# A change to a kernel

A Trainium2 kernel in raw Bass. Each change is traced through the code before it is run; then its result is given, and at the end why.

## The inputs

From the reference program:

~~~python
D_MODEL = 1024
BATCH = 1
SEQ = 256
DEPTH = 1
HEAD_DIM = 64
A_Q_HEADS = 8
A_KV_HEADS = 2
A_WINDOW = 128
B_GROUPS = ((128, 1), (512, 4), (2048, 16))
B_HEADS_PER_GROUP = 8
A_WIDTH = A_Q_HEADS * HEAD_DIM
B_WIDTH = B_HEADS_PER_GROUP * HEAD_DIM
N_BRANCHES = 2
N_BUCKETS = 32
MAX_DISTANCE = 1024
REL_HEADS = A_Q_HEADS + len(B_GROUPS) * B_HEADS_PER_GROUP
PROJ_SIZES = (A_WIDTH, A_KV_HEADS * HEAD_DIM, A_KV_HEADS * HEAD_DIM,
              len(B_GROUPS) * B_WIDTH, len(B_GROUPS) * B_WIDTH, len(B_GROUPS) * B_WIDTH,
              A_WIDTH, B_WIDTH, N_BRANCHES * D_MODEL)
IN_WIDTH = sum(PROJ_SIZES)
EPS = 1e-6
NEG_INF = -1e30
DEPTH_2 = 2
BRANCH_W = D_MODEL // 2
N_BRANCH = 3
NSA_HEADS = 8
NSA_GROUPS = 2
NSA_HPG = NSA_HEADS // NSA_GROUPS
NSA_DH = BRANCH_W // NSA_HEADS
NSA_KV = NSA_GROUPS * NSA_DH
CMP_BLOCK = 32
CMP_STRIDE = 16
CMP_HIDDEN = 2 * NSA_DH
SEL_BLOCK = 64
SEL_TOPK = 8
WINDOW = 512
Q_BLOCK = 128
RET_HEADS = 4
RET_DK = RET_DV // 2
def setup_inputs(seed=0):
    out = dict(first_inputs(seed))
    for name, value in second_inputs(seed + 1).items():
        if name != "x":
            out[name + "_2"] = value
    return out
def setup_inputs(seed=0):
    import zlib
    import numpy as np
    out = dict(_drawn_inputs(seed))
    spreads = {}
    factors = {'norm_gain': 8.0,
     'q_norm_a': 8.0,
     'k_norm_a': 8.0,
     'q_norm_b': 8.0,
     'k_norm_b': 8.0,
     'sink_a': 8.0,
     'b_merge': 8.0,
     'cmp_pe_k_2': 29.328,
     'ret_gn_2': 23.12,
     'conv_b_2': 162.706,
     'conv_ln_b_2': 51.696,
     'rel_table_2': 8.0,
     'norm_mix_2': 8.0,
     'cmp_w1_k_2': 8.0,
     'cmp_w2_k_2': 8.0,
     'cmp_pe_v_2': 8.0,
     'cmp_w1_v_2': 8.0,
     'cmp_w2_v_2': 8.0,
     'conv_w_2': 5.464,
     'conv_ln_g_2': 50.353,
     'norm_mlp_2': 8.0}
    for name, (base, spread) in spreads.items():
        noise = np.random.default_rng([zlib.crc32(name.encode()), seed]).standard_normal(out[name].shape)
        drawn = base * np.exp(spread * noise) if base else spread * noise
        out[name] = jnp.asarray(drawn.astype(out[name].dtype))
    for name, factor in factors.items():
        out[name] = (out[name] * factor).astype(out[name].dtype)
    return out
~~~

## The kernel

This version passes the check below. Parts that the changes do not touch are left out, as marked.

~~~python
from contextlib import ExitStack
import itertools
import numpy as np
import concourse.bass as bass
from concourse import mybir
F32 = mybir.dt.float32
F32R = mybir.dt.float32r
ALU = mybir.AluOpType
ACT = mybir.ActivationFunctionType
AX = mybir.AxisListType
P = 128
TOKENS, D = 256, 1024
NB = TOKENS // P
KC = D // P
HD = 64
H = 8
HALF = 4 * 512
PAIRS = [0, 4, 1, 5, 2, 6, 3, 7]
SLOTS = 6
HI_SLOTS = 3
EPS = 1e-6
MASKED = -1e30
LAYERS = 2
GROUPS = ((128, 1), (512, 4), (2048, 16))
N_CMP, CMP_STRIDE, CMP_LEN = 15, 16, 32
# ... lines 26 to 28 left out
TOEP = 3 * P
RUN = 2 * P
A_BIAS, B_BIAS = 2 * 3 * P, 5 * P
GELU_C, GELU_A = 0.7978845608028654, 0.044715
PAR_SIZES = dict(mlp=KC, gn=4, ln_g=4, ln_b=4, conv_b=4, conv_w=4 * TAPS, pe=32, w2k=P, w2v=HD)
PAR_AT, PAR = {}, 0
# ... lines 35 to 38 left out
FIRST = 20
FIRST_PANELS = ["qa", "kava", "qb0", "qb1", "qb2", "kb0", "kb1", "kb2", "vb0", "ga", "vb1", "vb2", "gb",
                "mg0", "mg1", "mg2", "mg3", "br00", "br01", "br10", "br11", "wo0", "wo1"]
NORMED = ["qa", "kava", "qb0", "qb1", "qb2", "kb0", "kb1", "kb2"]
# ... lines 43 to 45 left out
FIRST_WIDE = ["vb1", "vb2", "gb", "mg0", "mg1", "mg2", "mg3"]
LAYER_WIDE = ["qkr", "vr", "mg0", "mg1", "mg2", "mg3", "mg4", "mg5"]
# ... lines 48 to 62 left out
FIRST_HALVES = halves_of(FIRST_PANELS, ())
LAYER_HALVES = halves_of(LAYER_PANELS, ())
N_HALVES = len(LAYER_HALVES)
BY_TRANSFER = [f"{p}/1" for p in LAYER_WIDE[2:]]
BY_COLUMNS = ("cb", "ca", "k4", "q", *[f"ff{i}" for i in range(FF_PANELS)])
def transposed(name):
    return [f"{name}{b}" for b in range(NB)]
def by_columns(name):
    return [f"{name}{b}{i}" for i in range(2) for b in range(NB)]
def units_first():
    return [("A", h, 1) for h in PAIRS] + [("B", h, 2) for h in range(H)]
# ... lines 74 to 86 left out
    plan = {(p, s): [] for p in panels for s in range(KC)}
# ... lines 88 to 121 left out
FIRST_PLAN = make_plan(FIRST_WIDE, first_slots())
# ... lines 123 to 127 left out
def plan_tiles(plan, units):
    out = []
    for steps in plan.values():
        for e, u, *g in steps:
            if e == "S":
                out += [score_tile(units[2 * u + i], g[0]) for i in range(2)]
            elif e == "T":
                out += [f"T{units[u][0]}{units[u][1]}{g}" for g in range(units[u][2])]
            elif e in ("R0", "R2"):
                out += [e, f"R{int(e[1]) + 1}"]
            elif e == "g":
                out.append(f"g{u}")
            elif e in ("rot", "oR", "cv", "cz"):
                out += transposed(e)
# ... lines 142 to 149 stand in the diff
def last_half(name, p, halves):
    i = [h for h, _ in halves].index(name)
    return p.startswith("cmpH") or all(q != p for _, q in halves[i + 1:])
def used_before(name, halves):
# ... lines 154 to 159 stand in the diff
        self.before = before or [0] * buffers
        self.at, count = {}, list(self.before)
        start = sum(self.before)
        for i, n in enumerate(names):
# ... lines 164 to 166 left out
        self.after = count
        self.each = [c - b for c, b in zip(count, self.before)]
class Part:
    def __init__(self, tiles, panels, halves, high, names, l):
        self.turns = dict(tile=tiles, panel=panels, half=halves, high=high)
        self.halves = names
        self.l = l
    def turn(self, kind, name):
        t = self.turns[kind]
        b, before = t.at[name]
        return b, before if self.l is None else self.l * t.each[b] + before
# ... lines 178 to 192 left out
    at, end = {}, 0
    for name, size in sizes:
        at[name] = (end, end + size)
        end += size
    return at, end
AREA_1, END_1 = area_map([
    ("kbT", 3072), ("qbT", 3072), ("qaT", 1024), ("kaT", 256), ("va", 256), ("vb", 3072), ("sgb", 1024),
    ("mgt", 4096), ("L", 4 * 1024), ("PT", 2 * 1024), ("E", 2 * 2 * TOEP)])
# ... lines 201 to 206 left out
    at = AREA_2[name][0] + skip
# ... lines 208 to 219 left out
LOW_OF_BRANCH = (AREA_2["yc"], AREA_2["brT_lo"], within("L", 0, 1024))
# ... lines 221 to 226 left out
def block_kernel(nc, a, out):
    ctx = ExitStack()
    with ctx:
        def sb(name, *shape):
            return ctx.enter_context(nc.sbuf_tensor(name, [P, *shape], F32))
        def sem(name):
            return ctx.enter_context(nc.semaphore(name))
# ... lines 234 to 237 left out
        ring, ring_lo = both_types("ring", SLOTS + HI_SLOTS, HALF)
        hT = ctx.enter_context(nc.sbuf_tensor("hT", [P, 2, KC, TOKENS], F32R))
        hT_hi, hT_lo = hT[:, 0], hT[:, 1]
        x = sb("x", NB, D)
        tok = sb("tok", NB, D)
        ident = sb("ident", P)
        rope = sb("rope", NB, 2, HD // 2)
        par = sb("par", PAR)
        first = sb("first", FIRST)
        cw = sb("cw", 4, TAPS)
        fold = sb("fold", 2 * N_CMP)
        lnh = sb("lnh", 3, 4)
        stat = sb("stat", 256)
# ... lines 251 to 253 left out
        panel = [ctx.enter_context(nc.psum_tensor(f"panel{i}", [P, 2, 512], F32)) for i in range(2)]
        heads_out = ctx.enter_context(nc.psum_tensor("heads_out", [P, 2, TOKENS], F32))
# ... lines 256 to 258 left out
        def backwards(start, n, step=1, end=TOEP):
# ... lines 260 to 262 left out
        def one(name):
            if name == "sga":
                return decay[:, :, :].rearrange("p h t -> p (h t)")
            s, e = AREA_1[name]
            return area[:, s:e]
# ... lines 268 to 270 left out
        def parts(name, at, n):
            s = name[0] + at
            return area_r[:, s:s + n]
# ... lines 274 to 293 left out
        coef = stat[:, 190:222].rearrange("p (b u) -> p b u", b=2)
        zero = stat[:, 222:223]
        low = stat[:, 223:224]
        rstd_sq = st(232, 2)
        ss_last = st(238, 2)
# ... lines 299 to 305 stand in the diff
        first_high = sem("high_part_of_first_chunks_ready")
        first_low = sem("low_part_of_first_chunks_ready")
        par_loaded = sem("layer_parameters_loaded")
        bmerge_loaded = sem("merge_bias_loaded")
        gain_loaded = sem("norm_gain_loaded")
        x_high = sem("operand_high_part_ready")
        En_loaded = sem("layer_bias_loaded")
        E_loaded = [sem(f"head_bias{i}_loaded") for i in range(2)]
        E_used = sem("head_bias_used")
        half_loaded = [sem(f"half{i}_loaded") for i in range(SLOTS)]
        half_used = sem("half_used")
        high_ready = sem("high_part_ready")
        low_ready = sem("low_part_ready")
        negated = sem("negated_high_part_ready")
        low_added = [sem(f"low_part_of_slot{i}_added") for i in range(SLOTS)]
# ... lines 321 to 326 left out
        pad_ready = sem("constant_fill_ready")
# ... lines 328 to 391 left out
        part_1 = Part(TILES_1, PANELS_1, HALVES_1, HIGH_1, FIRST_HALVES, None)
        def layer(l):
            return Part(TILES_2, PANELS_2, HALVES_2, HIGH_2, LAYER_HALVES, l)
        def count(part, first_block, each, n):
            return n if part.l is None else part.l * each + (first_block + n)
# ... lines 397 to 402 left out
        def wait_used(eng, part, name):
# ... lines 404 to 408 left out
            else:
                n = used_before(name, part.halves)
                eng.wait_ge(half_used, count(part, PER["half_used"][0], PER["half_used"][1], n + 1))
        def width_of(name):
            return 4 * 280 if name.startswith("vsg") else 4 * 256 if name.startswith("kava") else HALF
        def places(part, n):
            if n < len(part.halves):
                name = part.halves[n][0]
                slot, before = part.turn("half", name)
                return name, slot, before, part.turns["high"].at[name][0]
            name = LAYER_HALVES[n - len(part.halves)][0]
            slot, before = HALVES_2.at[name]
# ... lines 421 to 425 left out
        def round_half(act, part, n):
            if past_end(part, n):
                return
            name, slot, before, hi = places(part, n)
            if n >= HI_SLOTS:
# ... lines 431 to 440 stand in the diff
        def by_transfer(part, n):
            if part.l is None:
                return n >= len(part.halves) and LAYER_HALVES[n - len(part.halves)][0] in BY_TRANSFER
            return LAYER_HALVES[n % N_HALVES][0] in BY_TRANSFER
        def lows_by_vector(part, n):
            if part.l is None:
                return min(n + 1, len(FIRST_HALVES)) + sum(h not in BY_TRANSFER for h, _ in LAYER_HALVES[:max(0, n + 1 - len(FIRST_HALVES))])
            done = sum(h not in BY_TRANSFER for h, _ in LAYER_HALVES[:n + 1]) + sum(h not in BY_TRANSFER for h, _ in LAYER_HALVES[:max(0, n + 1 - N_HALVES)])
            return len(FIRST_HALVES) + part.l * len(BY_VECTOR) + done
        def index_of(part, half):
            return [h for h, _ in part.halves].index(half)
        def round_after(act, part, *used):
            for half in used:
                round_half(act, part, index_of(part, half) + HI_SLOTS)
        def low_half(g, part, n):
            if past_end(part, n):
                return
            name, slot, _, hi = places(part, n)
# ... lines 459 to 474 stand in the diff
            return t[:, 4 * i:4 * i + 4, :].rearrange("p k (i b s) -> p k b i s", b=NB, s=2)[:, :, b]
        def first_branch_parts(t):
            if t == 0:
                return (parts(AREA_1["qaT"], 0, 1024).rearrange("p (c t) -> p c t", c=4),
# ... lines 479 to 485 left out
        def tile_of(eng, part, name):
            return tile[wait_done(eng, tile_done, part, "tile", name)]
        def panel_of(eng, part, name):
            return panel[wait_done(eng, panel_done, part, "panel", name)]
        def tile_sem(part, name):
            return tile_evicted[part.turn("tile", name)[0]]
# ... lines 492 to 504 left out
        def normalise_first(g, p):
# ... lines 506 to 520 left out
            else:
                unit = L[:, 2 * p % 4]
                g.tensor_tensor(unit, unit, c[:, :, 0:1].broadcast_to([P, NB, 2 * TOKENS]), ALU.mult).then_inc(scaled, 1)
        def normalise_layer(g, l, p):
# ... lines 525 to 532 left out
            g.tensor_tensor(spans[:, :, 1:3], c[:, 1].unsqueeze(2).broadcast_to([P, 2, 2]), gate[:, 1].unsqueeze(2).broadcast_to([P, 2, 2]),
                            ALU.mult).then_inc(pool_step, 1)
            g.wait_ge(pool_step, next(pool_steps))
            pair = two("L").rearrange("p (s j t) -> p s j t", s=4, t=P)[:, 2 * p % 4:2 * p % 4 + 2]
# ... lines 537 to 545 stand in the diff
                if i >= SLOTS:
                    wait_used(sp, part, part.halves[i - SLOTS][0])
                w = width_of(name)
                sp.dma_start(ring[:, slot, 0:w], source[:, 0:w]).then_inc(half_loaded[slot], 16)
            def load_first(i):
                name = FIRST_HALVES[i][0]
                load_half(part_1, name, a["w_first"][i])
# ... lines 553 to 559 stand in the diff
            for i in range(SLOTS, 20):
                load_first(i)
            Es = one("E").rearrange("p (s j) -> p s j", s=2)
            def load_bias(n):
                if n >= 2:
                    sp.wait_ge(E_used, n - 1)
                if n < 4:
                    sp.dma_start(Es[:, n % 2, 0:A_BIAS], a["first_bias"][n]).then_inc(E_loaded[n % 2], 16)
                else:
                    sp.dma_start(Es[:, n % 2, 0:B_BIAS], a["second_bias"][n - 4]).then_inc(E_loaded[n % 2], 16)
# ... lines 570 to 619 left out
            for b in range(NB):
                for c, ready in enumerate((result_high, result_ready)):
                    cs = slice(c * 512, (c + 1) * 512)
                    sp.wait_ge(ready, b + 1)
                    sp.dma_start(out.rearrange("(b p) d -> b p d", p=P)[b][:, cs], tok[:, b, cs]).then_inc(stored, 16)
            sp.wait_ge(stored, 64)
            sp.wait_ge(par_loaded, 16 * LAYERS)
            for s in range(SLOTS):
                sp.wait_ge(half_loaded[s], 16 * (HALVES_2.after[s] + (LAYERS - 1) * HALVES_2.each[s]))
        @block.tensor
        def _(pe):
# ... lines 631 to 635 left out
            def panel_for(part, name):
                b, before = part.turn("panel", name)
                if part.l is not None or before:
                    pe.wait_ge(panel_evicted[b], before * 2)
                return panel[b], panel_done[b]
            def wait_evicted(part, name):
                b, before = part.turn("tile", name)
                pe.wait_ge(tile_evicted[b], before + 1)
            def tile_after(part, name, names):
                for n in names:
                    if part.turn("tile", n)[0] != part.turn("tile", name)[0]:
# ... lines 647 to 655 stand in the diff
                    pe.wait_ge(low_ready, lows_by_vector(part, index_of(part, name)))
                return parts_of(part, name)
            def parts_of(part, name):
                return ring_lo[:, SLOTS + part.turn("high", name)[0], :], ring_lo[:, part.turn("half", name)[0], :]
            def both_parts(part, name):
                wait_parts(part, name)
                low, high = part.turn("half", name)[0], SLOTS + part.turn("high", name)[0]
                return ring_lo[:, low:high + 1:high - low, :]
            def rows_out(part, name, of, halves, width=512, plan=None, step=None, ready=None, after={}, by_block=False):
                ps, done = panel_for(part, name)
# ... lines 666 to 677 stand in the diff
                                          stop=False)
                        def low_weights(k, b):
                            return pe.matmul(ps[:, b, 0:width], of[0][:, 4 * i + k, b * P:(b + 1) * P], lo[:, k, :], start=False,
                                             stop=(i == len(halves) - 1 and k == 3))
                        for quarter in range(4):
# ... lines 683 to 685 left out
                            elif quarter == 2:
                                for b in range(NB):
                                    high_weights(3, b)
                                wait_parts(part, half)
                                for b in range(NB):
                                    low_weights(0, b)
                            else:
                                for k in range(1, 4):
                                    for b in range(NB):
                                        mm = low_weights(k, b)
                                mm.then_inc(done if i == len(halves) - 1 else half_used, 1)
# ... lines 697 to 702 left out
                    if by_block and i == len(halves) - 1:
                        wait_parts(part, half)
                        for b in range(NB):
                            for k in range(4):
                                high, low = (t[:, 4 * i + k, b * P:(b + 1) * P] for t in of)
                                pe.matmul(ps[:, b, 0:width], high, hi[:, k, :], start=False, stop=False)
                                pe.matmul(ps[:, b, 0:width], high, lo[:, k, :], start=False, stop=False)
# ... lines 710 to 733 stand in the diff
                    hi, lo = (w.rearrange("p (k n) -> p k n", k=KC) for w in wait_parts(part, f"{name}/{i}"))
                    for m in range(2):
                        cols, to = slice(m * P, (m + 1) * P), ps[:, i, m * TOKENS:(m + 1) * TOKENS]
                        for k in range(KC):
                            pe.matmul(to, hi[:, k, cols], hT_hi[:, k, :], start=(k == 0), stop=False)
                            pe.matmul(to, hi[:, k, cols], hT_lo[:, k, :], start=False, stop=False)
                            mm = pe.matmul(to, lo[:, k, cols], hT_hi[:, k, :], start=False, stop=(k == KC - 1))
                    mm.then_inc(half_used if i == 0 else done, 1)
            def wide_columns_out(part, i, groups=1, before_last=None, after={}):
                n = KC // groups
                for group in range(groups):
                    if group:
                        before_last()
                    for j in range(2):
                        name = f"ff{i}{j}"
                        if group == 0:
                            ps, done = panel_for(part, name)
                        else:
                            b, _ = part.turn("panel", name)
                            ps, done = panel[b], panel_done[b]
                        hi, lo = (w.rearrange("p (k n) -> p k n", k=KC) for w in wait_parts(part, f"ff{i}/{j}"))
# ... lines 755 to 767 left out
            def turn(part, name, source, n=4, rows=P):
                ps, done = tile_for(part, name)
                for i in range(n):
                    mm = pe.transpose(ps[0:rows, i * P:(i + 1) * P], source(i), ident[:, :])
                mm.then_inc(done, 1)
            def turn_columns(part, name, rows, i, ready, base):
                pe.wait_ge(ready, base + (i + 1))
                for b in range(NB):
                    turn(part, f"{name}{b}{i}", lambda c: rows[:, b, (4 * i + c) * P:(4 * i + c + 1) * P])
            def columns_ready(part, name, i):
                for b in range(NB):
                    wait_evicted(part, f"{name}{b}{i}")
            def project_merged(part, branch, of, last_chunk, base):
                rows_out(part, branch, of, [f"{branch}/0"], after={2: lambda: turn_columns(part, "m", tok, 0, merged, base)})
                rows_out(part, "wo0", of_h, two_halves("wo0"), ready=lambda i: columns_ready(part, "m", i),
                         after={2: lambda: turn_columns(part, "m", tok, 1, merged, base)})
# ... lines 784 to 789 left out
            def operand_ready(part, name):
                for b in range(NB):
                    for i in range(2):
                        wait_evicted(part, f"{name}{b}{i}")
# ... lines 794 to 805 stand in the diff
                for b in range(NB):
                    pe.wait_ge(head_normed, NB * n + b + 1)
# ... lines 808 to 815 stand in the diff
            qbT = one("qbT").rearrange("p (g c t) -> p g c t", g=3, c=4)
            kbT = one("kbT").rearrange("p (g c t) -> p g c t", g=3, c=4)
            va = one("va").rearrange("p (b n) -> p b n", b=2)
            vb = one("vb").rearrange("p (g b n) -> p g b n", g=3, b=2)
# ... lines 820 to 822 left out
            def scores_first(p, g):
                pair = units[2 * p:2 * p + 2]
                outs = [tile_for(part, score_tile(unit, g)) for unit in pair]
                mm = [None, None]
                for b in range(NB):
                    bs, to = slice(b * P, (b + 1) * P), slice(b * TOKENS, (b + 1) * TOKENS)
# ... lines 829 to 879 left out
            def outputs_first(p):
# ... lines 881 to 892 left out
                PT = one("PT").rearrange("p (s g b k t) -> p s g b k t", s=2, g=2, b=2, k=2)
# ... lines 894 to 918 left out
            for l in range(LAYERS):
# ... lines 920 to 936 left out
                PR = two("PR").rearrange("p (h n) -> p h n", h=RET_H)
# ... lines 938 to 1004 left out
                def outputs_layer(p):
# ... lines 1006 to 1012 left out
                    PT = two("PT").rearrange("p (s j) -> p s j", s=2)
# ... lines 1014 to 1100 left out
                for c in range(2):
                    rows_out(part, f"down{c}", hidden_parts(), [f"down{c}/{i}" for i in range(FF_PANELS)],
                             ready=lambda i: pe.wait_ge(squared, l * 8 + (i + 1)),
                             after=turn_next_at(part, 0, 8) if c == 1 and l < LAYERS - 1 else {},
                             by_block=c == 1 and l == LAYERS - 1)
        @block.scalar
        def _(act):
            def row_squares(b, n):
                return act.activation(tok[:, b, :], x[:, b, :], ACT.Square, accum_out=ss[:, b:b + 1]).then_inc(squares, 1)
            def evict_next(part, i, b):
                ps = tile_of(act, part, f"n{b}{i}")
                act.activation(hT_hi[:, 4 * i:4 * i + 4, b * P:(b + 1) * P], ps[:, :].rearrange("p (c t) -> p c t", c=4),
                               ACT.Copy).then_inc(x_high, 1)
            def finish_next(part):
                for b in range(NB):
                    act.wait_ge(h_ready, next_ready(part, 1, b))
                    if b:
                        act.wait_ge(squares, 2 + 4 * (0 if part.l is None else part.l + 1) + b)
# ... lines 1119 to 1144 stand in the diff
                p = NORMED[n]
                col = 8 + gain[p]
                for b in range(NB):
                    ps = tile_of(act, part, f"{p}{b}")
# ... lines 1149 to 1159 left out
                    act.activation(to, src, ACT.Identity, scale=first[:, col:col + 1])\
                       .then_inc(tile_sem(part, f"{p}{b}"), 1)
            act.wait_ge(pad_ready, PADS)
# ... lines 1163 to 1179 left out
            def step_first(e, u, g=0):
# ... lines 1181 to 1189 left out
                elif e == "T":
                    kind, h, n = units[u]
                    PT = one("PT").rearrange("p (s g j) -> p s g j", s=2, g=2)[:, u % 2]
# ... lines 1193 to 1264 left out
            for l in range(LAYERS):
# ... lines 1266 to 1293 left out
                def step_layer(e, u, g=0):
# ... lines 1295 to 1307 left out
                    elif e == "T":
                        kind, h, _ = units[u]
                        PT = two("PT").rearrange("p (s j) -> p s j", s=2)[:, u % 2]
# ... lines 1311 to 1429 left out
            for b in range(NB):
                if b:
                    act.wait_ge(squares, 4 * LAYERS + 2 + b)
                act.activation(unused, x[:, b, 0:512], ACT.Square, scale=D ** -0.5, accum_out=ss[:, b:b + 1]).then_inc(squares, 1)
            for b in range(NB):
                act.wait_ge(last_columns, b + 1)
                act.wait_ge(squares, 4 * LAYERS + 4 + b)
                act.activation(unused, x[:, b, 512:D], ACT.Square, scale=D ** -0.5, accum_out=ss_last[:, b:b + 1]).then_inc(squares, 1)
                act.wait_ge(last_root, b + 1)
                act.activation(tok[:, b, 0:512], tok[:, b, 0:512], ACT.Identity, scale=rstd[:, b:b + 1]).then_inc(result_high, 1)
        @block.vector
# ... lines 1441 to 1454 stand in the diff
                for n in range(lows[0], until):
                    low_half(v, part, n)
                lows[0] = until
            def operand_parts(part, tiles, b, i, gain):
                ps = tile_of(v, part, f"{tiles}{b}{i}")
                bs = slice(b * P, (b + 1) * P)
# ... lines 1461 to 1467 left out
                e.then_inc(tile_sem(part, f"{tiles}{b}{i}"), 1)
            def outputs_low_first(i):
                v.wait_ge(y_high, i + 1)
                hi, lo = (t[:, 2 * (i % 2):2 * (i % 2) + 2, :] for t in first_branch_parts(i // 2))
                v.tensor_tensor(lo, outputs_of_first(i).rearrange("p (c t) -> p c t", c=2), hi, ALU.subtract).then_inc(y_low, 1)
# ... lines 1473 to 1478 left out
            def scale_odd(p):
                u = 2 * p + 1
                L = one("L").rearrange("p (s b j) -> p s b j", s=4, b=2)[:, u % 4]
# ... lines 1482 to 1485 left out
            def low_tile(part, name, i, b, scale):
                ps = tile_of(v, part, f"{name}{b}{i}")
                ks, bs = slice(4 * i, 4 * i + 4), slice(b * P, (b + 1) * P)
                if part.l is None:
                    lo, of, hi = sorted_columns(hT_lo, i, b), ps[:, :].rearrange("p (c i s) -> p c i s", c=4, s=2), sorted_columns(hT_hi, i, b)
                else:
                    lo, of, hi = hT_lo[:, ks, bs], ps[:, :].rearrange("p (c t) -> p c t", c=4), hT_hi[:, ks, bs]
                v.scalar_tensor_tensor(lo, of, scale, hi, ALU.mult, ALU.subtract).then_inc(tile_sem(part, f"{name}{b}{i}"), 1)
            def merged_low(part, i, base):
# ... lines 1495 to 1517 stand in the diff
            staged = tok[:, :, :].rearrange("p b (s n) -> p b s n", s=2)
            units = units_first()
            Es = one("E").rearrange("p (s j) -> p s j", s=2)
            def bias_of(u):
                return u // 2 if u < H else u - 4
            def logits_group(u, g):
                kind, h, n = units[u]
                L = one("L").rearrange("p (s b j) -> p s b j", s=4, b=2)[:, u % 4]
# ... lines 1526 to 1533 left out
                for b in range(NB):
                    init = first[:, 12 + h:13 + h] if kind == "A" else low
                    if g == 0:
                        at = backwards(P * (1 - b), TOKENS, end=TOEP * (1 + (u % 2 if kind == "A" else 0)))
# ... lines 1538 to 1657 left out
            def add_columns(part, name, c, scale=None, split=False, ready=None):
                ps = panel_of(v, part, name)
                cs = slice(c * 512, (c + 1) * 512)
                for b in range(NB):
                    if scale is None:
                        v.tensor_tensor(x[:, b, cs], x[:, b, cs], ps[:, b, :], ALU.add).then_inc(panel_sem(part, name), 1)
# ... lines 1664 to 1669 left out
                    if ready:
                        v.drain().then_inc(ready, 1)
                v.drain().then_inc(x_updated, 1)
            def gain_columns(part, c, b):
                cs = slice(c * 512, (c + 1) * 512)
                v.tensor_tensor(tok[:, b, cs], x[:, b, cs], two("gain")[:, cs], ALU.mult).then_inc(h_ready, 1)
# ... lines 1676 to 1682 stand in the diff
                                    ALU.subtract).then_inc(tile_sem(part, f"n{b}{c}"), 1)
            def finish():
                last = layer(LAYERS - 1)
                gain = two("gain")
# ... lines 1687 to 1700 left out
                for b in range(NB):
                    v.wait_ge(last_root, b + 1)
                    v.tensor_scalar(tok[:, b, 512:D], tok[:, b, 512:D], rstd[:, b:b + 1], None, ALU.mult).then_inc(result_ready, 1)
# ... lines 1704 to 2151 left out
    at = np.arange(P)[:, None] + np.arange(P)[None, :]
# ... lines 2153 to 2160 left out
    first = np.stack(tiles((1, 0, -1), P, 1, 0), 2).reshape(2, H // 2, P, 3 * P).transpose(1, 2, 0, 3).reshape(H // 2, P, A_BIAS)
# ... lines 2162 to 2173 left out
    half = HD // 2
# ... lines 2175 to 2188 left out
def pack(inputs):
# ... lines 2190 to 2200 left out
        cs = slice(512 * c, 512 * c + 512)
# ... lines 2202 to 2204 left out
    halves = {p: chunks(c) for p, c in cols.items()}
    w_first = np.stack([pad_half(halves[p][int(n.split("/")[1])]) for n, p in FIRST_HALVES])
    w_layers, par = [], []
    for l in range(LAYERS):
        w = f["w_in_2"][l]
        at = dict(kc=512, vc=640, ks=768, vs=896, kw=1024, vw=1152)
# ... lines 2211 to 2229 left out
        halves = {p: column_chunks(c) if p in BY_COLUMNS else chunks(c) for p, c in cols.items()}
# ... lines 2231 to 2237 left out
        par.append(np.concatenate(
            [by_partition(f["norm_mlp_2"][l]), by_partition(f["ret_gn_2"][l]),
             by_partition(f["conv_ln_g_2"][l]), by_partition(f["conv_ln_b_2"][l]), by_partition(f["conv_b_2"][l]),
             f["conv_w_2"][l].T.reshape(4, P, TAPS).transpose(1, 0, 2).reshape(P, 4 * TAPS), *pe,
             f["cmp_w2_k_2"][l], f["cmp_w2_k_2"][l], f["cmp_w2_v_2"][l]], 1))
    w_layers += [np.zeros((P, HALF), np.float32)] * SLOTS
# ... lines 2244 to 2251 stand in the diff
        decay=decay_table(), rope=rope_table())
def kernel(**inputs):
    import concourse.bacc as bacc
    from concourse.bass_utils import run_bass_kernel_spmd
# ... lines 2256 to 2265 left out
~~~

## The check

Each version is built for the chip and then run in the instruction-level simulator with its race detector on. The run must end, and the outputs must be finite and agree with the reference within bounds. A version can fail by a data race, a semaphore race, a deadlock, NaN or inf, wrong values, a read of memory that it has not written, or a refusal by the build. The simulator fills memory that was never written with NaN and refuses most reads of bytes that still belong to an earlier tile.

## Change 1, to the kernel above

~~~diff
--- before.py
+++ after.py
@@ -142,8 +142,7 @@
             elif e not in ("V", "O", "E", "N", "X", "h", "cmpN", "ro0", "ro1"):
                 out.append(e)
     return out
-FIRST_TILES = (by_columns("x")
-               + [t for p in NORMED for t in transposed(p)] + plan_tiles(FIRST_PLAN, units_first())
+FIRST_TILES = ([t for p in NORMED for t in transposed(p)] + plan_tiles(FIRST_PLAN, units_first())
                + by_columns("m") + by_columns("n"))
 LAYER_TILES = (["rs"] + plan_tiles(LAYER_PLAN, units_layer())
                + by_columns("m") + by_columns("z") + by_columns("n"))
@@ -154,6 +153,9 @@
     i = [h for h, _ in halves].index(name)
     return sum(not last_half(h, p, halves) for h, p in halves[:i])
 PADS = 4
+WARM = 9
+X_CHUNKS = ((0, 1), (1, 2), (2, 4), (4, 8))
+QA_CHUNKS = ((0, 0, 1), (0, 1, 2), (0, 2, 4), (1, 0, 2), (1, 2, 4))
 X_UPDATES = 2 * (1 + 2 * LAYERS)
 class Turns:
     def __init__(self, names, buffers, before=None):
@@ -299,7 +301,13 @@
         rstd_half = st(234, 2)
         minus_one = st(236, 2)
         coef_of_spans = stat[:, 240:252].rearrange("p (i u j) -> p i u j", i=2, j=3)
-        loaded = sem("identity_and_first_gains_loaded")
+        loaded = sem("first_gains_loaded")
+        ident_loaded = sem("identity_loaded")
+        columns_loaded = [sem(f"x_columns{i}_loaded") for i in range(len(X_CHUNKS))]
+        qa_loaded = [sem(f"first_weights{i}_loaded") for i in range(3)]
+        columns_high = sem("high_part_of_x_columns_ready")
+        columns_low = sem("low_part_of_x_columns_ready")
+        zeros_ready = sem("zero_operands_ready")
         rope_loaded = sem("rotation_loaded")
         x_loaded = [sem(f"x{b}_loaded") for b in range(NB)]
         x_again = sem("x_in_natural_order_loaded")
@@ -431,10 +439,6 @@
                 wait_used(act, part, part.halves[n - HI_SLOTS][0])
             act.wait_ge(half_loaded[slot], before * 16 + 16)
             w = width_of(name)
-            if part.l is None and n == 0:
-                act.activation(ring_lo[:, SLOTS + hi, 0:w // 2], ring[:, slot, 0:w // 2], ACT.Copy).then_inc(first_high, 1)
-                act.activation(ring_lo[:, SLOTS + hi, w // 2:w], ring[:, slot, w // 2:w], ACT.Copy).then_inc(high_ready, 1)
-                return
             act.activation(ring_lo[:, SLOTS + hi, 0:w], ring[:, slot, 0:w], ACT.Copy).then_inc(high_ready, 1)
             if by_transfer(part, n):
                 act.activation(ring_lo[:, slot, 0:w], ring[:, slot, 0:w], ACT.Copy, scale=-1.0).then_inc(negated, 1)
@@ -459,16 +463,16 @@
             if by_transfer(part, n):
                 return
             w = width_of(name)
-            if part.l is None and n == 0:
-                g.wait_ge(first_high, 1)
-                g.tensor_tensor(ring_lo[:, slot, 0:w // 2], ring[:, slot, 0:w // 2], ring_lo[:, SLOTS + hi, 0:w // 2], ALU.subtract)\
-                 .then_inc(first_low, 1)
-                g.wait_ge(high_ready, 1)
-                g.tensor_tensor(ring_lo[:, slot, w // 2:w], ring[:, slot, w // 2:w], ring_lo[:, SLOTS + hi, w // 2:w], ALU.subtract)\
-                 .then_inc(low_ready, 1)
-                return
             g.wait_ge(high_ready, count(part, len(FIRST_HALVES), N_HALVES, n + 1))
             g.tensor_tensor(ring_lo[:, slot, 0:w], ring[:, slot, 0:w], ring_lo[:, SLOTS + hi, 0:w], ALU.subtract).then_inc(low_ready, 1)
+        def x_columns():
+            return one("mgt")[:, 0:KC * TOKENS].rearrange("p (k t) -> p k t", k=KC)
+        def qa_parts(k):
+            slot, hi = (part_1.turns[t].at[f"qa/{k // 4}"][0] for t in ("half", "high"))
+            cs = slice(k % 4 * 512, (k % 4 + 1) * 512)
+            return ring[:, slot, cs], ring_lo[:, SLOTS + hi, cs], ring_lo[:, slot, cs]
+        def qa_count(k):
+            return k - k // 4
         def next_ready(part, i, b):
             return (0 if part.l is None else 4 * (part.l + 1)) + 2 * i + b + 1
         def sorted_columns(t, i, b):
@@ -537,9 +541,10 @@
             g.tensor_tensor(pair, pair, spans.unsqueeze(3).broadcast_to([P, 2, 3, P]), ALU.mult).then_inc(scaled, 2)
         @block.sync
         def _(sp):
-            sorted_x = a["x"].rearrange("(i b s) d -> b i s d", b=NB, s=2)
-            sp.dma_start(x[:, 0, :], sorted_x[0]).then_inc(x_loaded[0], 16)
-            sp.dma_start(x[:, 1, :], sorted_x[1]).then_inc(x_loaded[1], 16)
+            for n, (i, s, end) in enumerate(QA_CHUNKS):
+                slot = part_1.turn("half", f"qa/{i}")[0]
+                ready = half_loaded[slot] if end == 4 else qa_loaded[n - i]
+                sp.dma_start(ring[:, slot, s * 512:end * 512], a["w_first"][i][:, s * 512:end * 512]).then_inc(ready, 16)
             def load_half(part, name, source):
                 i = [h for h, _ in part.halves].index(name)
                 slot = part.turn("half", name)[0]
@@ -553,7 +558,13 @@
                 if name == "mg0/0":
                     sp.dma_start(one("mgt").rearrange("p (c b n) -> p c b n", c=4, b=2)[:, :, 0, :],
                                  a["b_merge"].rearrange("(c n) -> c n", c=4).partition_broadcast(P)).then_inc(bmerge_loaded, 16)
-            for i in range(SLOTS):
+            sorted_x = a["x"].rearrange("(i b s) d -> b i s d", b=NB, s=2)
+            for i in range(2, 4):
+                load_first(i)
+            for b in range(NB):
+                sp.dma_start(x[:, b, :], sorted_x[b]).then_inc(x_loaded[b], 16)
+            sp.dma_start(ident[:, :], a["ident"]).then_inc(ident_loaded, 16)
+            for i in range(4, SLOTS):
                 load_first(i)
             sp.dma_start(rope[:, :, :, :], a["rope"]).then_inc(rope_loaded, 16)
             sp.dma_start(par[:, :], a["par"][0]).then_inc(par_loaded, 16)
@@ -647,9 +658,7 @@
                         wait_evicted(part, n)
                 return tile_for(part, name)
             def wait_parts(part, name):
-                if name == "qa/0":
-                    pe.wait_ge(first_low, 1)
-                elif part.l is not None and name in BY_TRANSFER:
+                if part.l is not None and name in BY_TRANSFER:
                     slot = part.turn("half", name)[0]
                     pe.wait_ge(low_added[slot], 16 * (part.l * len(TRANSFERS[slot]) + TRANSFERS[slot].index(name) + 1))
                 else:
@@ -666,12 +675,9 @@
                 for i, half in enumerate(halves):
                     if ready:
                         ready(i)
-                    if half == "qa/0":
-                        wait_parts(part, half)
-                    else:
-                        pe.wait_ge(high_ready, count(part, len(FIRST_HALVES), N_HALVES, index_of(part, half) + 1))
+                    pe.wait_ge(high_ready, count(part, len(FIRST_HALVES), N_HALVES, index_of(part, half) + 1))
                     hi, lo = (w[:, 0:4 * width].rearrange("p (k n) -> p k n", k=4) for w in parts_of(part, half))
-                    if half != "qa/0" and not (by_block and i == len(halves) - 1):
+                    if not (by_block and i == len(halves) - 1):
                         def high_weights(k, b):
                             for t in of:
                                 pe.matmul(ps[:, b, 0:width], t[:, 4 * i + k, b * P:(b + 1) * P], hi[:, k, :], start=(i == k == 0 and t is of[0]),
@@ -710,24 +716,6 @@
                                 mm = pe.matmul(ps[:, b, 0:width], low, hi[:, k, :], start=False, stop=(k == 3))
                             mm.then_inc(done if b else first_block_done, 1)
                         continue
-                    for k in range(4):
-                        first, last = i == 0 and k == 0, i == len(halves) - 1 and k == 3
-                        if half == "qa/0" and k == 2:
-                            pe.wait_ge(low_ready, 1)
-                        for b in range(NB):
-                            high, low = (t[:, 4 * i + k, b * P:(b + 1) * P] for t in of)
-                            pe.matmul(ps[:, b, 0:width], high, hi[:, k, :], start=first, stop=False)
-                            pe.matmul(ps[:, b, 0:width], high, lo[:, k, :], start=False, stop=False)
-                            mm = pe.matmul(ps[:, b, 0:width], low, hi[:, k, :], start=False, stop=last)
-                        if last:
-                            mm.then_inc(done, 1)
-                        elif k == 3:
-                            mm.then_inc(half_used, 1)
-                        if plan:
-                            for e in plan[name, 4 * i + k]:
-                                step(*e)
-                        if 4 * i + k in after:
-                            after[4 * i + k]()
             def columns_out(part, name):
                 ps, done = panel_for(part, name)
                 for i in range(2):
@@ -794,12 +782,37 @@
             of_h = (hT_hi, hT_lo)
             two_halves = lambda n: [f"{n}/0", f"{n}/1"]
             part = part_1
-            pe.wait_ge(loaded, 16 * 2)
-            for i in range(2):
-                for b in range(NB):
-                    if i == 0:
-                        pe.wait_ge(x_loaded[b], 16)
-                    turn(part, f"x{b}{i}", lambda c: x[:, b, (4 * i + c) * P:(4 * i + c + 1) * P])
+            pe.wait_ge(zeros_ready, 1)
+            zeros = parts(AREA_1["L"], 2048, P + 512)
+            for _ in range(WARM):
+                pe.matmul(heads_out[:, :, :].rearrange("p c t -> p (c t)"), zeros[:, 0:P], zeros[:, P:P + 512], start=True, stop=True)
+            def first_panel_products():
+                ps, done = panel_for(part, "qa")
+                def low_weights(k):
+                    if k % 4 == 3:
+                        pe.wait_ge(low_ready, k // 4 + 1)
+                    else:
+                        pe.wait_ge(first_low, qa_count(k) + 1)
+                    for b in range(NB):
+                        mm = pe.matmul(ps[:, b, :], hT_hi[:, k, b * P:(b + 1) * P], qa_parts(k)[2], start=False, stop=(k == KC - 1))
+                    if k == 3:
+                        mm.then_inc(half_used, 1)
+                    elif k == KC - 1:
+                        mm.then_inc(done, 1)
+                for k in range(KC):
+                    pe.wait_ge(columns_high, k + 1)
+                    if k % 4 == 3:
+                        pe.wait_ge(high_ready, k // 4 + 1)
+                    else:
+                        pe.wait_ge(first_high, qa_count(k) + 1)
+                    for b in range(NB):
+                        pe.matmul(ps[:, b, :], hT_hi[:, k, b * P:(b + 1) * P], qa_parts(k)[1], start=(k == 0), stop=False)
+                    if k:
+                        low_weights(k - 1)
+                    pe.wait_ge(columns_low, k + 1)
+                    for b in range(NB):
+                        pe.matmul(ps[:, b, :], hT_lo[:, k, b * P:(b + 1) * P], qa_parts(k)[1], start=False, stop=False)
+                low_weights(KC - 1)
             staged = tok[:, :, :].rearrange("p b (s n) -> p b s n", s=2)
             def turn_heads(n):
                 p = NORMED[n]
@@ -808,8 +821,12 @@
                     turn(part, f"{p}{b}", lambda c: staged[:, b, n % 2, c * P:(c + 1) * P], n=1 if p == "kava" else 4)
             for n, p in enumerate(FIRST_PANELS[:10]):
                 between = {3: lambda: turn_heads(0)} if p == "qb0" else {}
-                rows_out(part, p, of_h, two_halves(p), 256 if p == "kava" else 512,
-                         ready=(lambda i: columns_ready(part, "x", i)) if p == "qa" else None, after=between)
+                if p == "qa":
+                    first_panel_products()
+                    continue
+                if p == "qb0":
+                    pe.wait_ge(ident_loaded, 16)
+                rows_out(part, p, of_h, two_halves(p), 256 if p == "kava" else 512, after=between)
                 if 2 <= n <= len(NORMED):
                     turn_heads(n - 1)
             qaT, kaT = one("qaT").rearrange("p (c t) -> p c t", c=4), one("kaT")
@@ -1119,26 +1136,27 @@
                     act.activation(two("sq")[:, 0:D], x[:, b, :], ACT.Square, accum_out=ss[:, b:b + 1]).then_inc(squares, 1)
                     evict_next(part, 1, b)
             part = part_1
-            act.dma_start(ident[:, :], a["ident"]).then_inc(loaded, 16)
             act.dma_start(first[:, :], a["first"]).then_inc(loaded, 16)
-            act.wait_ge(loaded, 16 * 2)
-            def evict_x(i, b):
-                ps = tile_of(act, part, f"x{b}{i}")
-                for c in range(4):
-                    k = 4 * i + c
-                    e = act.activation(hT_hi[:, k, b * P:(b + 1) * P], ps[:, c * P:(c + 1) * P], ACT.Identity, scale=first[:, k:k + 1])
-                e.then_inc(x_high, 1)
-            for b in range(NB):
-                evict_x(0, b)
-            round_half(act, part, 0)
-            for b in range(NB):
-                evict_x(1, b)
-            round_half(act, part, 1)
+            for i, (s, end) in enumerate(X_CHUNKS):
+                act.dma_start(x_columns()[:, s:end, :], a["x_columns"][:, s:end, :]).then_inc(columns_loaded[i], 16)
+            act.wait_ge(pad_ready, 1)
+            act.activation(stat[:, 254:255], zero, ACT.Identity)
+            act.wait_ge(loaded, 16)
+            for k in range(KC):
+                for i, (s, _) in enumerate(X_CHUNKS):
+                    if s == k:
+                        act.wait_ge(columns_loaded[i], 16)
+                act.activation(hT_hi[:, k, :], x_columns()[:, k, :], ACT.Identity, scale=first[:, k:k + 1]).then_inc(columns_high, 1)
+                for n, (i, s, end) in enumerate(QA_CHUNKS):
+                    if 4 * i + s == k:
+                        act.wait_ge(half_loaded[part.turn("half", f"qa/{i}")[0]] if end == 4 else qa_loaded[n - i], 16)
+                whole, high, _ = qa_parts(k)
+                act.activation(high, whole, ACT.Copy).then_inc(high_ready if k % 4 == 3 else first_high, 1)
+            for n in range(2, HI_SLOTS):
+                round_half(act, part, n)
             for b in range(NB):
                 act.wait_ge(x_loaded[b], 16)
                 row_squares(b, b)
-            for n in range(2, HI_SLOTS):
-                round_half(act, part, n)
             squares_of = one("L")[:, 0:1024].rearrange("p (b n) -> p b n", b=2)
             gain = dict(qa=0, kava=1, qb0=2, qb1=2, qb2=2, kb0=3, kb1=3, kb2=3)
             def evict_heads(n):
@@ -1441,14 +1459,14 @@
         def _(v):
             part = part_1
             v.memset(zero, 0.0).then_inc(pad_ready, 1)
+            v.memset(parts(AREA_1["L"], 2048, P + 512), 0.0).then_inc(zeros_ready, 1)
             v.memset(low, -3.0e38).then_inc(pad_ready, 1)
             v.memset(half_power, -0.5).then_inc(pad_ready, 1)
             v.memset(minus_one, -1.0).then_inc(pad_ready, 1)
-            v.wait_ge(loaded, 16 * 2)
+            v.wait_ge(loaded, 16)
             for c in (8, 10):
                 e = v.tensor_scalar(first[:, c:c + 1], first[:, c:c + 1], HD ** -0.5, None, ALU.mult)
             e.then_inc(cw_ready, 1)
-            v.tensor_tensor(fold[0:4 * N_CMP, :], ident[0:4 * N_CMP, 0:2 * N_CMP], ident[0:4 * N_CMP, 2 * N_CMP:4 * N_CMP], ALU.add)
             lows = [0]
             def lows_to(part, half):
                 until = index_of(part, half) + HI_SLOTS + 1
@@ -1495,23 +1513,20 @@
                 for b in range(NB):
                     v.wait_ge(merged_high, base + (2 * i + b + 1))
                     low_tile(part, "m", i, b, 0.5)
-            def first_low_tile(i, b):
-                v.wait_ge(x_high, 2 * i + b + 1)
-                ps = tile_of(v, part, f"x{b}{i}")
-                bs = slice(b * P, (b + 1) * P)
-                for c in range(4):
-                    k = 4 * i + c
-                    e = v.scalar_tensor_tensor(hT_lo[:, k, bs], ps[:, c * P:(c + 1) * P], first[:, k:k + 1], hT_hi[:, k, bs],
-                                               ALU.mult, ALU.subtract)
-                e.then_inc(tile_sem(part, f"x{b}{i}"), 1)
-            for b in range(NB):
-                first_low_tile(0, b)
-            low_half(v, part, 0)
-            for b in range(NB):
-                first_low_tile(1, b)
-            low_half(v, part, 1)
+            for k in range(KC):
+                v.wait_ge(columns_high, k + 1)
+                v.scalar_tensor_tensor(hT_lo[:, k, :], x_columns()[:, k, :], first[:, k:k + 1], hT_hi[:, k, :], ALU.mult, ALU.subtract)\
+                 .then_inc(columns_low, 1)
+                if k % 4 == 3:
+                    v.wait_ge(high_ready, k // 4 + 1)
+                else:
+                    v.wait_ge(first_high, qa_count(k) + 1)
+                whole, high, low_part = qa_parts(k)
+                v.tensor_tensor(low_part, whole, high, ALU.subtract).then_inc(low_ready if k % 4 == 3 else first_low, 1)
             for n in range(2, HI_SLOTS):
                 low_half(v, part, n)
+            v.wait_ge(ident_loaded, 16)
+            v.tensor_tensor(fold[0:4 * N_CMP, :], ident[0:4 * N_CMP, 0:2 * N_CMP], ident[0:4 * N_CMP, 2 * N_CMP:4 * N_CMP], ALU.add)
             v.wait_ge(rstd_ready, 1)
             lows[0] = HI_SLOTS
             squares_of = one("L")[:, 0:1024].rearrange("p (b n) -> p b n", b=2)
@@ -1676,7 +1691,7 @@
             def next_low(part, c):
                 bd = 1 if part.l is None else part.l + 2
                 for b in range(NB):
-                    v.wait_ge(x_high, 4 * bd + 2 * c + b + 1)
+                    v.wait_ge(x_high, 4 * (bd - 1) + 2 * c + b + 1)
                     ps = tile_of(v, part, f"n{b}{c}")
                     ks, bs = slice(4 * c, 4 * c + 4), slice(b * P, (b + 1) * P)
                     v.tensor_tensor(hT_lo[:, ks, bs], ps[:, :].rearrange("p (c t) -> p c t", c=4), hT_hi[:, ks, bs],
@@ -2244,8 +2259,9 @@
     par.append(np.zeros((P, PAR), np.float32))
     gains = np.stack([np.concatenate([f[n][0], f[n][0]]) for n in ("q_norm_a", "k_norm_a", "q_norm_b", "k_norm_b")], 1)
     first_bias, second_bias, later_bias = bias_tables(f["rel_bias"], f["rel_table_2"])
+    x_sorted = f["x"][0].reshape(P // 2, NB, 2, D).transpose(1, 0, 2, 3).reshape(TOKENS, D)
     return dict(
-        x=f["x"][0], w_first=w_first, w_layers=np.stack(w_layers), par=np.stack(par),
+        x=f["x"][0], x_columns=x_sorted.T.reshape(KC, P, TOKENS).transpose(1, 0, 2), w_first=w_first, w_layers=np.stack(w_layers), par=np.stack(par),
         first=np.concatenate([by_partition(f["norm_gain"][0]), gains, np.tile(f["sink_a"][0:1], (P, 1))], 1),
         first_bias=first_bias, second_bias=second_bias, later_bias=later_bias, b_merge=f["b_merge"][0].reshape(-1),
         gains=np.concatenate([f["norm_mix_2"], f["norm_final_2"][None]]), ident=np.eye(P, dtype=np.float32),
~~~

### Trace

1. Diff in order.
 - `FIRST_TILES` loses the four x tiles.
 - `WARM`, `X_CHUNKS` and `QA_CHUNKS` appear.
 - `loaded` covers only the gains. New semaphores are `ident_loaded`, four `columns_loaded`, three `qa_loaded`, `columns_high`, `columns_low` and `zeros_ready`.
 - `round_half` and `low_half` lose their n == 0 branches.
 - `x_columns`, `qa_parts` and `qa_count` are added.
 - Sync loads qa in five pieces, then halves 2 and 3, x, ident, halves 4 and 5.
 - `wait_parts` and `rows_out` lose the qa/0 case and the tail loop.
 - PE drops the x transposes, runs nine zero matmuls into `heads_out`, then `first_panel_products`.
 - Scalar and Vector build hT and the qa parts chunk by chunk. `fold` moves later.
 - `next_low` counts x_high from 4 * (bd - 1). `pack` adds `x_columns`.

2. qa loads. n=0 (0,0,1) goes to qa_loaded[0], n=1 to qa_loaded[1], n=2 ends at 4 and goes to half_loaded of qa/0. n=3, i=1 gives n - i = 2, so qa_loaded[2]; n=4 goes to half_loaded of qa/1. Each semaphore gets one 16, and the half totals stay one load per slot. Scalar waits where 4*i + s == k, at k = 0, 1, 2, 4, 6, with the same formula. The pieces cover 0:2048 of each half. No piece is read early.

3. Part counts. `qa_count(k) + 1` gives 1, 2, 3 for k = 0, 1, 2 and 4, 5, 6 for k = 4, 5, 6. k = 3 and 7 use high_ready 1 and 2, and low_ready 1 and 2. `round_half` of half 2 brings high_ready to 3; `low_half` of half 2 waits for n + 1 = 3 and brings low_ready to 3. `lows_by_vector` expects 3 there too. Later constants hold.

4. Can Vector overwrite a qa chunk while Scalar still reads it? Vector writes `low_part` into the loaded slot after waiting for the increment on Scalar's copy of that chunk, which fires at completion. PE reads the high part from another ring slot and the low part only after first_low or low_ready. The other chunks' DMAs touch disjoint columns.

5. PE products. k=0: start=True once in each of the two panel banks, then hT_lo times high. k=1: high, then `low_weights(0)`, then hT_lo. k=3: high, `low_weights(2)`, hT_lo. k=4: high, then `low_weights(3)` with half_used +1; both other products of k=3 were issued before it, and matmuls complete in order, as the Trainium skill's TensorE page says. k=7 ends with `low_weights(7)`, stop=True, done +1. Three products per k, one half_used and one done, as `last_half` expects. `panel_for` waits for nothing, since before is 0.

6. Column order. `sorted_x` puts token 4i + 2b + s in block b, row 2i + s. `reshape(64, NB, 2, D).transpose(1, 0, 2, 3)` gives the same. `.T.reshape(KC, P, TOKENS).transpose(1, 0, 2)` places feature k*128 + p at [p, k, token]. This equals what the transposes produced, and first[:, k] is the right gain. The array is a non-contiguous numpy view; how kernel() passes it is left out.

7. x_columns lives in mgt, 2048 of 4096 columns. Does the b_merge DMA at mg0/0 hit it too soon? mg0 is panel 13, so its half is far past SLOTS, and the sync queue has by then waited through `wait_used` on halves after qa. PE reached those after columns_high 8 and columns_low 8, which follow both readers' last reads. Ordered. Each X_CHUNKS start (0, 1, 2, 4) has its wait on Scalar; Vector reads only after columns_high k + 1. Both engines waited `loaded` 16 before the gains.

8. Zeros. L holds 4096 columns; 2048 + 640 = 2688 fits. The memset increments zeros_ready and PE waits for 1, so no NaN is read. Output is [128, 512] fp32, one bank, start=True. The next visible writer of that L slot is the logits code for u = 2 on Vector, fed by later PE score tiles; `squares_of` uses only 0:1024. A later heads_out group comes from PE itself. The memset has a float32r destination in SBUF: a 4-byte dtype, but the Trainium skill does not say whether memset takes it. This remains an open build risk.

9. Scalar's warm activation reads `zero` after pad_ready 1. Vector alone is seen incrementing pad_ready, and its first increment is on that memset; the four memsets still make PADS = 4. It writes stat column 254, past `coef_of_spans` at 240:252. The lines that might name other columns are left out; no visible line reads 254.

10. Moved waits. The old PE wait `loaded` 32 covered ident; now PE waits `ident_loaded` before qb0, whose k = 3 hook runs `turn_heads(0)`, the first transpose. kava and qa use no ident. Vector waits `ident_loaded` before `fold`. fold was already behind the cw_ready increment, so its consumers never depended on that count; they come in the layers, after later Vector increments. x is now waited only by Scalar before `row_squares`. Any other `loaded` wait, on GpSimd for instance, is left out.

11. x_high. Four increments vanish. Part one's `evict_next` yields 1 to 4, and `next_low` with bd = 1 waits 2c + b + 1, so 1 to 4; layer 0 has bd = 2 and waits 5 to 8. Consistent. The wait in front of the x_again load is left out.

12. Tile turns. With panel 4 banks and heads_out 1, at most three tile banks remain. Removing four names shifts the rotation, but `tile_for`, `tile_of` and `tile_sem` all look names up, and the distance between uses of one bank is unchanged. Layer turns start from sum(before), so they shift with it. No deadlock arises.

13. Removed tail loop. The quartered path took every half except qa/0 and the by_block last half, and the latter ends in `continue`. Only qa/0 reached the tail, and qa no longer calls `rows_out`.

14. Progress. Sync issues halves 2 to 5 without waits. Scalar needs only DMAs up to `row_squares`; Vector needs Scalar and ident; PE needs both. Nothing in this prologue waits on a later PE result, so no cycle forms.

15. No fault follows from the printed lines. The riskiest new access is x_columns inside mgt, closed by the waits on columns_high and columns_low ahead of the half_used that gates the mg0/0 load. Residual risk is the float32r memset and unseen waits. The forecast is a pass.

Verdict before the run: it passes the check (chance of passing: 77 in 100).

### Result

The version was refused by the build.

~~~text
AssertionError: memset: ap has dtype dt.float32r, which MEMSET cannot write (the compiler back end fails NEFF generation with NCC_IXCG864, an ISA check); memset a float32 bitcast of the access pattern instead, ap.bitcast(dt.float32), which fills it with the constant's float32 bits (a float32r matmul truncates the low 12 mantissa bits of whatever the tile holds)
  line 2279, in kernel: block_kernel(nc, args, out)
  line 1458, in block_kernel: @block.vector
  line 1462, in _: v.memset(parts(AREA_1["L"], 2048, P + 512), 0.0).then_inc(zeros_ready, 1)
~~~

## Trying a fix

Step 8 left this open. The message's line 1462 is that `v.memset` over `parts(AREA_1["L"], 2048, P + 512)`, a slice of `area_r` in `dt.float32r`, which MEMSET cannot write. The other printed memsets fill `stat` columns. The repair must present these bytes as float32.

~~~diff
--- before.py
+++ after.py
@@ -1460,5 +1460,5 @@
             part = part_1
             v.memset(zero, 0.0).then_inc(pad_ready, 1)
-            v.memset(parts(AREA_1["L"], 2048, P + 512), 0.0).then_inc(zeros_ready, 1)
+            v.memset(parts(AREA_1["L"], 2048, P + 512).bitcast(F32), 0.0).then_inc(zeros_ready, 1)
             v.memset(low, -3.0e38).then_inc(pad_ready, 1)
             v.memset(half_power, -0.5).then_inc(pad_ready, 1)
~~~

The bitcast keeps the same 640 columns and the same increment, so `zeros_ready` and the nine warm matmuls are unchanged, and zero bits remain zero when read as float32r. No count or space moves. The remaining risk is a fault that the refusal hid: an unseen wait on `loaded` or `x_high`, or the way `kernel()` passes `x_columns`. The trace found none of these at a printed line, so a pass is likelier. Chance of passing: 77 in 100.

The patched version passed the check.

The run confirms that the bitcast cures the fault for the check: the build accepts the memset, and none of the risks named in the forecast showed. It does not test the patched version on a chip. The patch keeps the whole change and adds no order. "The other printed memsets fill `stat` columns" rests partly on left-out lines: only `zero` and `low` are printed as slices of `stat`, and the definitions of `half_power` and of `st` are not shown.

## Why change 1 failed

The rule that decides the case comes from the build's message: MEMSET may not write an access pattern whose dtype is float32r, whatever its element size. Before the change no printed memset aimed at a float32r view; `zero` and `low` are slices of `stat`, which `sb` allocates as F32. PE still reads the same bytes through `zeros`, and zero has no low mantissa bits to lose.

On a chip. The build refuses this version, so no program exists and nothing reaches a chip.

The trace in hindsight. Step 8 reached the right line and asked the right question, but left it as "an open build risk", and step 15 forecast a pass although the case had not been closed. Calling float32r "a 4-byte dtype" gave mild support at most: size does not show that an instruction may write a dtype.

The printed code offered a contrast. The visible writes to `hT_hi` through `act.activation` and to `hT_lo` through `v.scalar_tensor_tensor` are arithmetic or copy instructions, so they were no precedent for a memset into a float32r view. No other printed line supplies one.

Step 12's claim that "the distance between uses of one bank is unchanged" was not derived from printed lines; the passing run of the patched version shows no fault there. Step 14's "Scalar needs only DMAs up to `row_squares`" is false: Scalar also waits for `pad_ready` 1. Vector's first memset posts that count before any printed Vector wait, so this closes no cycle. The counts in steps 2, 3, 5 and 11 recount correctly.

To carry over. When a change adds a memset on a view, trace the view's helper to its dtype: MEMSET cannot write float32r, but it can zero-fill float32r matmul operands through a float32 view of the same bytes, such as a bitcast.
